# A change to a kernel

A Trainium2 kernel in raw Bass. Each change is traced through the code before it is run; then its result is given, and at the end why.

## The inputs

From the reference program:

~~~python
D_MODEL = 1024
BATCH = 1
SEQ = 512
DEPTH = 2
N_MIXERS = 2
N_ATTN_LAYERS = (DEPTH + 1) // 2
N_RWKV_LAYERS = DEPTH // 2
HEAD_DIM = 64
N_HEADS = D_MODEL // HEAD_DIM
N_META = 16
BLOCK = 128
D_FF = ((-(-8 * D_MODEL // 3)) + 255) // 256 * 256
DECAY_LORA = max(32, int(round(1.8 * D_MODEL ** 0.5 / 32)) * 32)
AAA_LORA = max(32, int(round(1.8 * D_MODEL ** 0.5 / 32)) * 32)
MV_LORA = max(32, int(round(1.3 * D_MODEL ** 0.5 / 32)) * 32)
GATE_LORA = max(32, int(round(0.6 * D_MODEL ** 0.8 / 32)) * 32)
RMS_EPS = 1e-6
GN_EPS = 64e-5
L2_EPS = 1e-12
kernel_name = 'hybrid_stickbreak_rwkv7_block'
_drawn_inputs = setup_inputs
def setup_inputs(seed: int = 0) -> dict:
    key = jax.random.key(seed)
    ks = jax.random.split(key, 32)
    D, H, N, F = D_MODEL, N_HEADS, HEAD_DIM, D_FF
    NA, NR = N_ATTN_LAYERS, N_RWKV_LAYERS
    def nrm(k, shape, scale):
        return jax.random.normal(k, shape, jnp.float32) * scale
    return {
        'x': nrm(ks[0], (BATCH, SEQ, D), 1.0),
        'meta_tokens': nrm(ks[1], (N_META, D), 1.0),
        'attn_norm': 1.0 + nrm(ks[2], (NA, D), 0.05),
        'w_qkv': nrm(ks[3], (NA, D, 3 * D), D ** -0.5),
        'w_o_attn': nrm(ks[4], (NA, D, D), D ** -0.5),
        'rwkv_norm': 1.0 + nrm(ks[5], (NR, D), 0.05),
        'rwkv_mu': jax.random.uniform(ks[6], (NR, 6, D), jnp.float32),
        'w_rkv': nrm(ks[7], (NR, 3, D, D), D ** -0.5),
        'w_o_rwkv': nrm(ks[8], (NR, D, D), D ** -0.5),
        'w0': jax.random.uniform(ks[9], (NR, D), jnp.float32, minval=-6.5, maxval=-1.5),
        'w1': nrm(ks[10], (NR, D, DECAY_LORA), D ** -0.5),
        'w2': nrm(ks[11], (NR, DECAY_LORA, D), DECAY_LORA ** -0.5),
        'a0': nrm(ks[12], (NR, D), 0.1),
        'a1': nrm(ks[13], (NR, D, AAA_LORA), D ** -0.5),
        'a2': nrm(ks[14], (NR, AAA_LORA, D), AAA_LORA ** -0.5),
        'v0': 1.0 + nrm(ks[15], (NR, D), 0.1),
        'v1': nrm(ks[16], (NR, D, MV_LORA), D ** -0.5),
        'v2': nrm(ks[17], (NR, MV_LORA, D), MV_LORA ** -0.5),
        'g1': nrm(ks[18], (NR, D, GATE_LORA), D ** -0.5),
        'g2': nrm(ks[19], (NR, GATE_LORA, D), GATE_LORA ** -0.5),
        'k_k': 0.85 + nrm(ks[20], (NR, D), 0.05),
        'k_a': 1.0 + nrm(ks[21], (NR, D), 0.05),
        'r_k': nrm(ks[22], (NR, H, N), 0.1),
        'ln_x_w': 1.0 + nrm(ks[23], (NR, D), 0.05),
        'ln_x_b': nrm(ks[24], (NR, D), 0.01),
        'ffn_norm': 1.0 + nrm(ks[25], (DEPTH, D), 0.05),
        'w_ffn_in': nrm(ks[26], (DEPTH, D, 2 * F), D ** -0.5),
        'w_ffn_out': nrm(ks[27], (DEPTH, F, D), F ** -0.5),
        'final_norm': 1.0 + nrm(ks[28], (D,), 0.05),
    }
def setup_inputs(seed=0):
    import zlib
    import numpy as np
    out = dict(_drawn_inputs(seed))
    spreads = {}
    factors = {'w1': 2.951,
     'w2': 2.902,
     'a0': 3.776,
     'v0': 72.452,
     'k_k': 2.712,
     'ln_x_w': 2.853,
     'ln_x_b': 8.0,
     'v1': 2.739,
     'v2': 2.753}
    for name, (base, spread) in spreads.items():
        noise = np.random.default_rng([zlib.crc32(name.encode()), seed]).standard_normal(out[name].shape)
        drawn = base * np.exp(spread * noise) if base else spread * noise
        out[name] = jnp.asarray(drawn.astype(out[name].dtype))
    for name, factor in factors.items():
        out[name] = (out[name] * factor).astype(out[name].dtype)
    return out
~~~

## The kernel

This version passes the check below. Parts that the changes do not touch are left out, as marked.

~~~python
import math
import concourse.bass as bass
from concourse import mybir
from concourse.alu_op_type import AluOpType as ALU
from contextlib import ExitStack
F32 = mybir.dt.float32
F32R = mybir.dt.float32r
BF16 = mybir.dt.bfloat16
ACT = mybir.ActivationFunctionType
ds = bass.ds
P = 128
D = 1024
# ... lines 13 to 20 left out
H = 16
# ... lines 22 to 26 left out
C = 64
CHUNKS = -(-T // C)
TP = CHUNKS * C
# ... lines 30 to 50 left out
def setup(nc, d, ctx):
# ... lines 52 to 54 left out
    k.sb = lambda name, shape, dt=F32: ctx.enter_context(nc.sbuf_tensor(name, shape, dt))
# ... lines 56 to 71 left out
    k.psg = ctx.enter_context(nc.psum_tensor("psg", [P, 4, 512], F32))
# ... lines 73 to 112 left out
def halves(k, j):
    return k.psg[:, 2 * j:2 * j + 2, 0:k.half]
# ... lines 115 to 120 left out
PIECES = [(0, 0, 512, 0, META), (1, 0, 400, 1, 128), (1, 400, 32, 0, 0), (2, 0, 272, 2, 256), (2, 272, 144, 3, 384),
# ... lines 122 to 129 left out
def piece_cols(n, skip=0):
    bank, col, width, _, _ = PIECES[n]
    return slice(BANK_AT[bank] + col + skip, BANK_AT[bank] + col + width)
class Attention:
# ... lines 134 to 170 left out
    def banks(self, i):
        k = self.k
        if i == 0:
            return k.psg[:, 0, 0:HALF], k.psg[:, 1, 0:HALF]
        return k.psg[:, 3, 0:HALF], k.psx[:, 3, 0:HALF]
    def scores(self, hp, which):
        banks, width, _ = NEAR[which]
        return (self.k.psg, self.k.psx)[hp][:, banks, 0:width]
# ... lines 179 to 199 left out
    def scalar(self, act):
# ... lines 201 to 255 left out
        for p in range(PAIRS):
# ... lines 257 to 278 left out
            nc.scalar.activation(b.o_hi[:, p, META:T], k.psg[:, 0, :], ACT.Copy)
            nc.scalar.activation(b.o_hi[:, p, 0:META], k.psg[:, 1, 0:META], ACT.Copy).then_inc(self.ohi_r.h, 1)
# ... lines 281 to 283 left out
    def vector(self, dve):
# ... lines 285 to 342 left out
        nc.vector.tensor_copy(k.vec[:, 0, :], k.psg[:, 3, 0:KT])
        nc.vector.tensor_copy(k.res[:, :, 0:META], k.psg[:, 2, 0:P].rearrange("p (m t) -> p m t", t=META))\
# ... lines 345 to 355 left out
        nc.vector.tensor_copy(flat(k.vec[:])[:, KT:], k.psg[:, 2, P + KT:P + len(VECTORS) * KT])
# ... lines 357 to 362 left out
        for p in range(PAIRS):
# ... lines 364 to 387 left out
            nc.vector.tensor_copy(b.vtok[:, 0:4, :], k.psg[:, 0, :].rearrange("p (g f) -> p g f", g=4))
            nc.vector.tensor_copy(b.vtok[0:META, 4, :], k.psg[0:META, 1, 0:P]).then_inc(self.vt_r.h, 1)
# ... lines 390 to 393 left out
            nc.vector.tensor_tensor(b.o_lo[:, p, 0:META], k.psg[:, 1, 0:META], b.o_hi[:, p, 0:META].bitcast(F32), ALU.subtract)
            nc.vector.tensor_tensor(b.o_lo[:, p, META:T], k.psg[:, 0, :], b.o_hi[:, p, META:T].bitcast(F32),
# ... lines 396 to 448 left out
    def tensor(self, pe, out):
        k, b, nc = self.k, self.b, self.k.nc
        mm = nc.tensor.matmul
# ... lines 452 to 461 left out
        def products(i, t, c):
            j, out = i % 2, self.banks(i)[c]
            hi, lo = k.x_hi[:, t, c * HALF:c * HALF + HALF], k.x_lo[:, t, c * HALF:c * HALF + HALF]
            for n, (w, x) in enumerate(((k.w_hi[j], hi), (k.w_hi[j], lo), (k.w_lo[j], hi))):
                done = mm(out, w[:, t, :], x, start=t == 0 and n == 0, stop=t == KT - 1 and n == 2)
# ... lines 467 to 476 left out
        def z(p):
# ... lines 478 to 483 left out
            for bank, col, width, key, t0 in PIECES:
                if key == 2:
                    self.wait_freed(pe, 3 * p + 1)
                for hp, ps in enumerate((k.psg, k.psx)):
                    rows = slice(HD * hp, HD * hp + HD)
                    mm(ps[:, bank, col:col + width], b.kk[rows, key * P:key * P + P], b.q[rows, t0:t0 + width],
                       start=col == 0, stop=True, skip_group_check=True)
            for hp, ps in enumerate((k.psg, k.psx)):
                for bank, col, width, key, t0 in PIECES[:3]:
                    skip = t0 - key * P
                    size = min(width, P - skip)
                    mm(ps[:, bank, col:col + size], b.ident_b[:], b.neg[:, 0, skip:skip + size], start=False, stop=True,
                       skip_group_check=True)
                bank, col, width, key, t0 = PIECES[5]
                mm(ps[:, bank, col:col + width], b.ident_b[:], b.neg[:, 0, 0:width], start=False, stop=True,
                   skip_group_check=True)
                (bank, _, first, _, _), (_, _, width, _, _) = PIECES[3:5]
                both = flat(ps[:])[:, bank * 512:bank * 512 + 2 * first].rearrange("p (a w) -> p a w", w=first)[:, :, 0:P]
                done = mm(both, b.ident_b[:], b.neg[:], start=False, stop=True, skip_group_check=True)
                done.then_inc(self.z_d.h, 1)
        def own_block(p, hp):
            ps = (k.psg, k.psx)[hp]
            pe.wait_ge(self.rlo_near.h, 2 * p + hp + 1)
            pe.wait_ge(self.rlo_far.h, 2 * p + hp + 1)
            for bank, (at, end) in enumerate(zip(BANK_AT, BANK_AT[1:] + [SCORES])):
                for r in (b.rest_hi[hp], b.rest_lo[hp]):
                    mm(ps[:, bank, 0:end - at], b.tri[:], r[:, at:end], start=False, stop=True, skip_group_check=True)
        def later_blocks(p, hp):
            ps = (k.psg, k.psx)[hp]
            pe.wait_ge(self.slo_r.h, 2 * p + hp + 1)
            for a, c in ((0, 1), (1, 3), (3, 4), (4, 5)):
                bank, col, width, key, t0 = PIECES[a]
                _, _, width2, _, t2 = PIECES[c]
                at, cols = col + t2 - t0, piece_cols(c)
                for r in (b.sum_hi[hp], b.sum_lo[hp]):
                    done = mm(ps[:, bank, at:at + width2], b.minus[:], r[:, cols.start - 512:cols.stop - 512], start=False,
                              stop=True, skip_group_check=True)
            done.then_inc(self.later_d.h, 1)
        def turn_v(p):
            self.wait_freed(pe, 3 * p + 2)
            pe.wait_ge(self.att_r.h, 4 * p + 2)
            for g in range(5):
                size = P if g < 4 else META
                out = k.psg[:, 0, g * P:g * P + P] if g < 4 else k.psg[0:META, 1, 0:P]
                done = nc.tensor.transpose(out, b.v[:, g * P:g * P + size], k.ident[:])
            done.then_inc(self.vt_d.h, 1)
        def values(p):
            pe.wait_ge(self.vt_r.h, p + 1)
            pe.wait_ge(self.att_r.h, 4 * p + 4)
            for a, (bank, col, width, key, t0) in enumerate(PIECES):
                for hp in range(2):
                    rows = slice(HD * hp, HD * hp + HD)
                    if a != 2:
                        mm(k.psg[rows, 0, t0 - META:SEQ], b.vtok[:, key, rows], b.att[hp][:, piece_cols(a)], start=a == 0,
                           stop=a == 5, skip_group_check=True)
            for hp in range(2):
                rows = slice(HD * hp, HD * hp + HD)
                at = piece_cols(2).start
                done = mm(k.psg[rows, 1, 0:META], b.vtok[:, 0, rows], b.att[hp][:, at:at + META], start=True, stop=True,
# ... lines 543 to 546 left out
        for m in range(KT):
            nc.tensor.transpose(k.psg[:, 2, m * META:m * META + META], b.tok[0:META, 0, m * P:m * P + P],
                                k.ident[0:META, 0:META])
        nc.tensor.transpose(k.psg[:, 3, 0:KT], b.rows[0:KT, 0, :], k.ident[0:KT, 0:KT]).then_inc(self.first_d.h, 1)
# ... lines 551 to 554 left out
        for t in range(KT + lag):
# ... lines 556 to 567 left out
            if t == KT:
                pe.wait_ge(self.acc_r.h, KT - 1)
                for c in range(2):
                    mm(k.psx[:, c, 0:HALF], k.ones[:], b.acc[:, c * HALF:c * HALF + HALF], start=True, stop=False)
                pe.wait_ge(self.sq_r.h, KT)
                for c in range(2):
                    done = mm(k.psx[:, c, 0:HALF], k.ones[:], b.sq[(KT - 1) % 2][:, c * HALF:c * HALF + HALF], start=False,
# ... lines 575 to 579 left out
        nc.tensor.transpose(k.psg[:, 2, P:2 * P], b.rows[:, 0, :], k.ident[:])
        nc.tensor.transpose(k.psg[:, 2, 2 * P:2 * P + left], b.rows[0:left, 1, :], k.ident[0:left, 0:left])\
# ... lines 582 to 637 left out
def unit_products(k, pe, u, rows, spans, x_hi, x_lo, first, last):
    j = u % 2
    for c, (at, size) in enumerate(spans):
        for t in rows:
            hi, lo = x_hi[:, t, at:at + size], x_lo[:, t, at:at + size]
            for n, (w, x) in enumerate(((k.w_hi[j], hi), (k.w_hi[j], lo), (k.w_lo[j], hi))):
                done = k.nc.tensor.matmul(k.psg[:, 2 * j + c, 0:size], w[:, t, :], x,
# ... lines 645 to 648 left out
class Mlp:
# ... lines 650 to 673 left out
    def psum(self, j):
        return self.k.psg[:, 2 * j:2 * j + len(self.spans), 0:self.size]
    def bank(self, i, c):
        k = self.k
        if self.n == 0 and i < 2:
            return (k.psx[:, c, 0:HALF] if i else (k.psg, k.psx)[c][:, 3, 0:HALF])
        return k.psg[:, 2 * ((self.u0 + i) % 2) + c, 0:self.size]
# ... lines 681 to 747 left out
    def vector(self, dve, b):
# ... lines 749 to 771 left out
        def residual(i, m):
            self.wait_done(dve, i)
            if self.n == 0 and i == 0:
                row = k.res[:, m, :]
                nc.vector.tensor_tensor(row[:, 0:HALF], row[:, 0:HALF], self.bank(i, 0), ALU.add)
                nc.vector.tensor_tensor(row[:, HALF:T], row[:, HALF:T], self.bank(i, 1), ALU.add).then_inc(self.freed(i), 1)
# ... lines 778 to 784 left out
        def residual_half(i, m, c):
            self.wait_done(dve, i)
            row = k.res[:, m, c * HALF:c * HALF + HALF]
            nc.vector.tensor_tensor(row, row, self.bank(i, c), ALU.add).then_inc(self.freed(i), 1)
# ... lines 789 to 865 left out
    def tail_scalar(self, act, b):
# ... lines 867 to 880 left out
        nc.scalar.activation(b.rs4[:], k.psg[:, 1, 0:2 * GROUPS].rearrange("p (g o) -> p g o", o=2)[:, :, 0], ACT.Ln,
# ... lines 882 to 942 left out
    def tail_sums(self, pe, b):
        k = self.k
        pe.wait_ge(self.acc_r.h, 2 * KT - 1)
        for g in range(GROUPS):
            at = META + g * P
            k.nc.tensor.matmul(k.psg[:, 1, 2 * g:2 * g + 2], b.acc[:, at:at + P], k.ones[:, 0:2], start=g == 0, stop=True,
                               skip_group_check=True)
        pe.wait_ge(self.sq_r.h, 2 * KT)
        for g in range(GROUPS):
            at = META + g * P
            done = k.nc.tensor.matmul(k.psg[:, 1, 2 * g:2 * g + 2], b.sq[(KT - 1) % 2][:, at:at + P], k.ones[:, 0:2],
# ... lines 954 to 979 left out
    def tensor(self, pe, b):
# ... lines 981 to 986 left out
        def products(i, rows, x_hi, x_lo, count, spans=None):
            return unit_products(k, pe, self.u0 + i, rows, spans or self.spans, x_hi, x_lo, 0, count - 1)
# ... lines 989 to 1041 left out
    def part(self, pe, i, t, x_hi, x_lo, count, c):
# ... lines 1043 to 1045 left out
        for n, (w, x) in enumerate(((k.w_hi[j], hi), (k.w_hi[j], lo), (k.w_lo[j], hi))):
            done = k.nc.tensor.matmul(self.bank(i, c), w[:, t, :], x, start=t == 0 and n == 0,
                                      stop=t == count - 1 and n == 2)
# ... lines 1049 to 1166 left out
class Front:
# ... lines 1168 to 1315 left out
    def sync(self, sp):
        k, r = self.k, self.r
        for i in range(2, FRONT_UNITS):
# ... lines 1319 to 1323 left out
            if i == 3:
                sp.wait_ge(self.rs_r.h, 2)
                sp.dma_start(r.kk_in[:, :, PAD:TP], k.v_first).then_inc(self.vf_in.h, 16)
                sp.dma_start(k.res_kept, k.res[:]).then_inc(self.spilled.h, 16)
    def scalar(self, act):
# ... lines 1329 to 1353 left out
        def r_evict(m):
            i = R_UNITS[m]
            self.wait_done(act, i)
            nc.scalar.activation(r.rr[:, m, C:TP], k.psg[:, 2 * ((self.u0 + i) % 2), :], ACT.Copy)\
# ... lines 1358 to 1362 left out
        def k_evict(m):
            act.wait_ge(self.v_step.h, 3 * m + 3)
            evict(r.kk_in, K_UNITS, m)
        def square(m):
# ... lines 1367 to 1369 left out
            nc.scalar.activation(r.sq[m % 2][:].rearrange("p (a b) -> p a b", a=2), real(r.kk_in, m), ACT.Square,
                                 scale=vcol(k, 'k_k')(m))
            nc.scalar.activation(r.sq_hi[m % 2][:].rearrange("p (a b) -> p a b", a=2), real(r.kk_in, m), ACT.Square,
# ... lines 1373 to 1484 left out
        nc.scalar.activation(r.ghid_hi[:], r.ghid[:], ACT.Copy).then_inc(self.gh_hi.h, 1)
# ... lines 1486 to 1503 left out
        nc.scalar.activation(r.ch.w_inv[:], r.gs[:, :, 0:C], ACT.Exp, scale=-DECAY).then_inc(r.ch.exps.h, 1)
        r_evict(6)
        r_evict(7)
    def vector(self, dve):
# ... lines 1508 to 1515 left out
        def v_evict(m):
            first, out = r.kk_in[:, m, PAD:TP], r.vv[:, m, PAD:TP]
# ... lines 1518 to 1530 left out
        def key_unit(m):
            dve.wait_ge(self.spread_d.h, m + 1)
            nc.vector.scalar_tensor_tensor(real(r.xn, m), real(r.kk_in, m), vcol(k, 'k_k')(m),
# ... lines 1534 to 1536 left out
            nc.vector.tensor_tensor(real(r.kk_in, m), real(r.kk_in, m), r.ka[m % 2].rearrange("p (a b) -> p a b", a=2),
# ... lines 1538 to 1623 left out
        square_low(5)
        mixed(*range(40, 48))
        self.weights_lo(dve, 21)
        square_low(6)
        lowered(40, 42, 44, 46)
        square_low(7)
        hidden_low(3, LORA['a'][2], halves(k, (self.u0 + A1) % 2), self.freed(A1))
        self.weights_lo(dve, 22)
        dve.wait_ge(self.sums_d.h, KT)
        nc.vector.tensor_scalar(r.n16[:].rearrange("p (a b) -> p a b", a=2), k.psx[0:2 * HALVES, 0:2, 0:HALF], 1e-24,
                                None, ALU.max).then_inc(self.norm_r.h, 1)
        self.weights_lo(dve, 23)
        running(4)
        running(5)
        self.weights_lo(dve, 24)
        dve.wait_ge(self.norm_r.h, 2)
        nc.vector.reciprocal(r.n16[:], r.n16[:]).then_inc(self.norm_r.h, 1)
        self.weights_lo(dve, 25)
        low = slice(HALVES, 2 * HALVES)
        dve.wait_ge(self.norm_r.h, 4)
        nc.vector.tensor_tensor(r.n_split[low, :], r.n16[low, :], r.n_split[low, :].bitcast(F32),
                                ALU.subtract).then_inc(self.norm_r.h, 1)
        running(6)
        running(7)
        self.weights_lo(dve, 26)
        dve.wait_ge(self.gh_hi.h, 1)
        nc.vector.tensor_tensor(r.ghid_lo, r.ghid[:, 0, :], r.ghid_hi[:, 0, :].bitcast(F32), ALU.subtract)
        for at in (G_REST, 3 * G_REST):
            part = slice(at, at + G_REST)
            nc.vector.tensor_tensor(r.ghid_hi[part, 1, :], r.ghid[part, 1, :], r.ghid_hi[part, 1, :].bitcast(F32), ALU.subtract)
        key_unit(0)
        key_unit(1)
        self.weights_lo(dve, 27)
        key_unit(2)
        key_unit(3)
        self.weights_lo(dve, 28)
        key_unit(4)
        key_unit(5)
        self.weights_lo(dve, 29)
        key_unit(6)
        key_unit(7)
        nc.vector.memset(r.ch.w_ext[:, :, 0:1], 1.0).then_inc(self.v_step.h, 1)
        dve.wait_ge(self.v_step.h, 3 * KT + 1)
        dve.wait_ge(r.ch.exps.h, 1)
# ... lines 1668 to 1673 stand in the diff
        at = VECTORS.index(('mu', 0))
        nc.gpsimd.tensor_scalar(r.omu[:], k.vec[:, at:at + 6, :], -1.0, 1.0, ALU.mult, ALU.add).then_inc(self.const_r.h, 1)
        nc.gpsimd.tensor_scalar(r.omka[:], k.vec[:, n, :], -1.0, 1.0, ALU.mult, ALU.add)
        nc.gpsimd.memset(r.heads[:], 0.0).then_inc(k.pads.h, 1)
        pool.wait_ge(k.pads.h, 1)
        nc.gpsimd.memset(r.heads[0:HD, 0:HD], 1.0)
        nc.gpsimd.memset(r.heads[HD:P, HD:P], 1.0).then_inc(k.pads.h, 1)
        pool.wait_ge(k.pads.h, 2)
        pick, put = r.pick_raw, r.put_raw
        nc.gpsimd.memset(pick[:], 1.0).then_inc(k.pads.h, 1)
        nc.gpsimd.memset(put[:], 1.0).then_inc(k.pads.h, 1)
        pool.wait_ge(k.pads.h, 4)
        n = 4
        for part in (slice(0, HALVES), slice(HALVES, 2 * HALVES)):
            for base, sign in ((0, 1), (HD - 1, -1)):
                nc.gpsimd.affine_select(out=pick[:, :, part], in_=pick[:, :, part], compare_op=ALU.is_ge, fill=0.0, base=base,
                                        pattern=[[2 * HD * sign, KT], [-HD * sign, HALVES]],
                                        channel_multiplier=sign).then_inc(k.pads.h, 1)
                pool.wait_ge(k.pads.h, n + 1)
                nc.gpsimd.affine_select(out=put[part], in_=put[part], compare_op=ALU.is_ge, fill=0.0, base=base,
                                        pattern=[[2 * HD * sign, KT], [sign, P]],
                                        channel_multiplier=-HD * sign).then_inc(k.pads.h, 1)
                pool.wait_ge(k.pads.h, n + 2)
                n += 2
        nc.gpsimd.tensor_copy(r.pick[:], pick[:]).then_inc(k.pads.h, 1)
        nc.gpsimd.tensor_copy(r.put[:], put[:]).then_inc(k.pads.h, 1)
        chunk_masks(k, r.ch, pool)
        pool.wait_ge(self.rs_r.h, 1)
        nc.gpsimd.memset(r.xn[:, :, 0:1], 0.0).then_inc(self.pads_r.h, 1)
        pool.wait_ge(self.rs_r.h, 2)
        nc.gpsimd.memset(r.reset[:], 1.0).then_inc(k.pads.h, 1)
        pool.wait_ge(k.pads.h, 15)
        nc.gpsimd.memset(r.reset[:].rearrange("p (c t) -> p c t", t=C)[:, :, 0:1], 0.0)
        for t in (r.aa, r.vv, r.kk_in, r.gs):
            if t is r.gs:
                pool.wait_ge(self.small_d.h, 1)
            nc.gpsimd.memset(t[:, :, 0:PAD], 0.0).then_inc(self.pads_r.h, 1)
        pool.wait_ge(self.mix_r.h, 7 * KT)
        nc.gpsimd.memset(r.xn[:, :, 0:PAD], 0.0).then_inc(self.pads_r.h, 1)
        for m in range(KT):
            pool.wait_ge(self.kk_r.h, 2 * m + 1)
            pool.wait_ge(self.ka_r.h, m + 1)
            done = nc.gpsimd.tensor_tensor(r.aa[:, m, PAD:TP], r.aa[:, m, PAD:TP], r.xn[:, m, PAD:TP], ALU.mult)
        done.then_inc(k.pads.h, 1)
        pool.wait_ge(k.pads.h, 16)
        pool.wait_ge(r.ch.exps.h, 1)
# ... lines 1720 to 1726 stand in the diff
            u = self.u0 + i
            pe.wait_ge(k.lo_ready[u % 2].h, u // 2 + 1)
            pe.wait_ge(k.psum_free[u % 2].h, u // 2 + 1)
            return u % 2
        def row_products(i, n, c, beside=None, each=3):
            j, t = (self.u0 + i) % 2, n % KT
            hi, lo = self.dest(n)
            at, size = self.spans(n)[c]
            for a, (w, x) in enumerate(((k.w_hi[j], hi), (k.w_hi[j], lo), (k.w_lo[j], hi))):
                done = nc.tensor.matmul(k.psg[:, 2 * j + c, 0:size], w[:, t, :], x[:, at:at + size],
                                        start=t == 0 and a == 0, stop=t == KT - 1 and a == 2)
                if beside is not None and a % each == each - 1:
                    beside()
            if t == KT - 1 and c == len(self.spans(n)) - 1:
                done.then_inc(k.unit_done[j].h, 1)
        def unit(i, first):
            begin(i)
            for c in range(len(self.spans(first))):
                for t in range(KT):
                    row_products(i, first + t, c)
        def unit_by_rows(i, first):
            begin(i)
            for t in range(KT):
                self.wait_low(pe, first + t)
                for c in range(len(self.spans(first))):
                    row_products(i, first + t, c)
        def second_begin(i):
            u = self.u0 + i
            pe.wait_ge(k.lo_ready[u % 2].h, u // 2 + 1)
            pe.sem_inc(k.psum_free[u % 2].h, 1)
        def second_row(i, which, m):
            j = (self.u0 + i) % 2
            s = KT * which + m
            if s >= 2:
                pe.wait_ge(self.turn_r.h, s - 1)
            for half in range(2):
                cols = slice(half * HALF, half * HALF + HALF)
                parts = (k.w_hi[j],) if i == V2 else (k.w_hi[j], k.w_lo[j])
                for w in parts:
                    done = nc.tensor.matmul(k.psx[:, 2 * (m % 2) + half, 0:HALF], w[:, m, :], r.hid_s[:, cols],
                                            start=w is parts[0], stop=w is parts[-1])
            done.then_inc(self.turn_d.h if m < KT - 1 else k.unit_done[j].h, 1)
        def unit_beside(i, first, s, which):
# ... lines 1770 to 1854 left out
        unit(K_UNITS[7], MIX_K)
        head_sums(5)
        unit_by_rows(A1, MIX_A)
        head_sums(6)
        unit_by_rows(R_UNITS[0], MIX_R)
        head_sums(7)
        self.wait_freed(pe, A1)
        pe.wait_ge(self.norm_r.h, 1)
        unit_beside(R_UNITS[1], MIX_R, A2, 2)
        unit(R_UNITS[2], MIX_R)
        unit(R_UNITS[3], MIX_R)
        spread(0, 1)
        unit(R_UNITS[4], MIX_R)
        spread(2, 3)
        unit(R_UNITS[5], MIX_R)
        spread(4, 5)
        unit(R_UNITS[6], MIX_R)
        spread(6, 7)
        unit(R_UNITS[7], MIX_R)
def chunk_masks(k, ch, pool):
    nc = k.nc
    fills = [(ch.incl, 1.0), (ch.strict, 1.0), (ch.eye, 0.0), (ch.first_t, 1.0), (ch.first_s, 1.0)]
    fills += [(e, 1.0) for e in ch.cross]
    for t, value in fills:
        nc.gpsimd.memset(t[:], value).then_inc(ch.mk.h, 1)
    n = len(fills)
    pool.wait_ge(ch.mk.h, n)
    for hp in range(2):
        rows = slice(C * hp, C * hp + C)
        steps = [(ch.incl[rows, :], ALU.is_ge, 0.0, 0, [[1, C]], -1),
                 (ch.strict[rows, :], ALU.is_gt, 0.0, 0, [[1, C]], -1),
                 (ch.eye[rows, :], ALU.not_equal, 1.0, 0, [[1, C]], -1),
                 (ch.first_t[rows, :], ALU.is_equal, 0.0, 0, [[-2, C // 2]], 1),
                 (ch.first_s[rows, :], ALU.is_equal, 0.0, -1, [[-2, C // 2]], 1)]
        for e, mask in enumerate(ch.cross):
            w = 2 ** (e + 1)
            view = mask[rows, :].rearrange("p (g w) -> p g w", w=w)
            steps.append((view, ALU.is_ge, 0.0, 0, [[-2 * w, C // (2 * w)], [0, w]], 1))
            steps.append((view, ALU.is_ge, 0.0, w - 1, [[2 * w, C // (2 * w)], [0, w]], -1))
        for view, op, fill, base, pattern, by in steps:
            nc.gpsimd.affine_select(out=view, in_=view, compare_op=op, fill=fill, base=base, pattern=pattern,
                                    channel_multiplier=by).then_inc(ch.mk.h, 1)
            n += 1
            pool.wait_ge(ch.mk.h, n)
# ... lines 1899 to 1904 stand in the diff
    return t.rearrange("p m (g two w) -> p m g two w", two=2, w=w)[:, :, :, odd, :]
def chunk_stage(k, r, g2, wo):
    nc = k.nc
    with ExitStack() as tmp:
        below, spent, above = Area(nc, k.low_base, k.w_base), Area(nc, k.w_base, k.high_base), Area(nc, r.first_end, r.kept)
        def sb(name, shape, dt=F32):
            return (below if name in BELOW else spent if name in SPENT else above).tile(name, shape, dt)
        ch = r.ch
        ch.state = sb("state", [P, KT, C])
        ar, bkt = [ch.ar0, sb("ar1", [P, KT, 2, C])], [sb(f"bkt{q}", [P, KT, 2, C]) for q in range(2)]
        uv, arm = ([sb(f"{n}{q}", [P, H, C]) for q in range(2)] for n in ("uv", "arm"))
        xt, av = ([sb(f"{n}{q}", [P, KT, C]) for q in range(2)] for n in ("xt", "av"))
        w_end = [sb(f"w_end{q}", [P, KT, 1]) for q in range(2)]
        bk, akm = ch.bk, sb("akm", [P, H, C])
        low, xs, wt = (sb(n, [P, KT, C]) for n in ("low", "xs", "wt"))
        vc = sb("vc", [P, KT, 2, C])
        quarter = sb("quarter", [P, KT, HC])
        half_unit = KT * C // P
        turned = [k.raw[n // 2][:, (n % 2) * half_unit:(n % 2 + 1) * half_unit, :].rearrange("p a (b c) -> p (a b) c", c=C)
                  for n in range(4)]
        exps = ch.exps
        (vc_r, wend_r, ar_r, bk_r, lps, low_r, tb_d, bkt_r, tv_d, uvv_r, quad, arm_r, av_d, av_r, eye_r, xt_r, xs_r,
         x_step, t_d, t_r, quarter_r, dx_d, w_d, wt_r, u_d, u_r, y_d, y_r, s_d, s_step, state_r, settled, ones_r, zero_r) = (
            k.sem("c_" + n) for n in (
                "vcopied", "w_end", "ar", "bk", "lproduct", "low", "bk_turned", "bkt", "v_turned", "uv_v", "quad",
                "arm", "av_done", "av", "eye", "xt", "xs", "x_step", "t_done", "t", "quarter", "dx", "w_done", "w", "u_done",
                "u", "y_done", "y", "s_done", "s_step", "state", "settled", "first_set", "zeroed"))
        bank = [k.psg[:, n, :].rearrange("p (m c) -> p m c", c=C) for n in range(4)]
        bank += [k.psx[:, n, :].rearrange("p (m c) -> p m c", c=C) for n in range(4)]
        a_ps, l_ps, wy_ps, s_ps = bank[1], bank[3], bank[3], bank[6]
        dt_ps, dx_ps, t_ps = (k.psg[:, n, 0:KT * HC].rearrange("p (m c) -> p m c", c=HC) for n in range(3))
        first_s_ps, first_t_ps = (k.psx[:, n, 0:KT * HC].rearrange("p (m c) -> p m c", c=HC) for n in (2, 3))
        pair_ps, u_ps = k.psx[:, 0:2, :], k.psx[:, 2:4, :]
        heads = [(h, h // 2, slice(HD * (h % 2), HD * (h % 2) + HD)) for h in range(H)]
        def across(rows):
            return slice(P - C - rows.start, P - rows.start)
        levels = LEVELS - 1
        first_levels = (META - 1).bit_length() - 1
        def levels_of(n):
            return first_levels if n == 0 else levels
        def level_count(n, e):
            return e + 1 if n == 0 else levels * n + (first_levels - levels + e + 1)
        def t_count(n, e):
            return e + 1 if n == 0 else (levels - 1) * n + (first_levels - levels + e + 2)
# ... lines 1949 to 1965 left out
        with nc.Block() as block:
# ... lines 1967 to 1978 left out
            def _(act):
                def decays(n):
                    nc.scalar.activation(ch.w_ext[:, :, 1:C + 1], chunk(r.gs, n), ACT.Exp, scale=DECAY)
                    nc.scalar.activation(ch.w_inv[:], chunk(r.gs, n), ACT.Exp, scale=-DECAY).then_inc(exps.h, 1)
# ... lines 1983 to 2043 left out
            def _(pool):
                def products(n):
# ... lines 2046 to 2048 left out
                    nc.gpsimd.tensor_tensor(bk[:, :, 0, :], chunk(r.aa, n), ch.w_inv[:], ALU.mult)
                    nc.gpsimd.tensor_tensor(bk[:, :, 1, :], chunk(r.kk_in, n), ch.w_inv[:], ALU.mult).then_inc(bk_r.h, 1)
# ... lines 2051 to 2145 left out
                            nc.vector.scalar_tensor_tensor(wt[:], wy_ps, -1.0, av[q][:], ALU.mult, ALU.subtract)\
                                .then_inc(wt_r.h, 1)
                        else:
                            nc.vector.tensor_scalar(wt[:], av[q][:], -1.0, None, ALU.mult).then_inc(wt_r.h, 1)
                        if not prep:
                            for j in range(2):
                                unit_lo(k, dve, u0 + j, KT)
                    if prep:
                        next_xt(n, p, 0)
                        next_xs(n, 0)
                        next_t(n, 1)
                        next_xt(n, p, 1)
                        next_xs(n, 1)
                        keys(n, 0)
                        next_t(n, 2)
                        reads(n, p, 0)
                        if c == -1:
                            products(n + 1, q)
                        next_xt(n, p, 2)
                        next_xs(n, 2)
                        if levels_of(n) == levels:
                            next_t(n, 3)
                        keys(n, 1)
                        if levels_of(n) == levels:
                            next_xt(n, p, 3)
                            next_xs(n, 3)
                        reads(n, p, 1)
                    if chain and prep:
                        dve.wait_ge(s_d.h, c + 1)
                        nc.vector.tensor_tensor(ch.state[:], ch.state[:], s_ps, ALU.add).then_inc(s_step.h, 1)
                        dve.wait_ge(s_step.h, c + 1)
                        dve.wait_ge(wend_r.h, c + 1)
                        nc.vector.tensor_tensor(ch.state[:], ch.state[:], w_end[q][:].broadcast_to([P, KT, C]),
                                                ALU.mult).then_inc(state_r.h, 1)
                    if ahead and c >= 0:
                        products(n + 1, q)
                    if prep and levels_of(n) == levels:
                        next_xt(n, p, levels - 1)
                products(0, 0)
                dve.wait_ge(zero_r.h, len(turned) + 1)
                steps(dve, step)
            @block.tensor
            def _(pe):
# ... lines 2189 to 2194 stand in the diff
                        pe.wait_ge(bk_r.h, n)
                    if n > 1:
                        if n > 2:
                            pe.wait_ge(y_r.h, n - 2)
                        pe.wait_ge(s_step.h, n - 1)
                        pe.wait_ge(gate_r.h, n - 1)
                    settle()
                    for m in range(KT):
                        for h, _, rows in heads[2 * m:2 * m + 2]:
                            mm(first_t_ps[rows, m, :], bk[rows, m, 0, :], block_cols(ar[p][rows, m, 0, :], 1, 1)
                               .rearrange("p g w -> p (g w)"), start=True, stop=True)
                        for h, _, rows in heads[2 * m:2 * m + 2]:
                            mm(first_s_ps[across(rows), m, :], ar[p][rows, m, 0, :], block_cols(bk[rows, m, 0, :], 1, 0)
                               .rearrange("p g w -> p (g w)"), start=True, stop=True)
                        for h, _, rows in heads[2 * m:2 * m + 2]:
                            last = mm(l_ps[rows, m, :], ar[p][rows, m, 0, :], bk[rows, m, 0, :], start=True, stop=True)
                    last.then_inc(lps.h, 1)
                def turn_bk(n):
                    if n:
                        pe.wait_ge(arm_r.h, 2 * n)
                    for m in range(KT):
                        last = nc.tensor.transpose(pair_ps[:, m // 4, (m % 4) * P:(m % 4) * P + P],
                                                   bk[:, m, :, :].rearrange("p a c -> p (a c)"), k.ident[:])
                    last.then_inc(tb_d.h, 1)
                def turn_v(n):
                    pe.wait_ge(vc_r.h, n + 1)
                    pe.wait_ge(bkt_r.h, n + 1)
                    settle()
                    for m in range(KT):
                        last = nc.tensor.transpose(pair_ps[:, m // 4, (m % 4) * P:(m % 4) * P + P],
                                                   vc[:, m, :, :].rearrange("p a c -> p (a c)"), k.ident[:])
                    last.then_inc(tv_d.h, 1)
                def quads(n, p, half, parts=(0, 1)):
                    if half == 0 and parts[0] == 0:
                        pe.wait_ge(uvv_r.h, n + 1)
                    elif half == 1 and parts[0] == 0:
                        pe.wait_ge(arm_r.h, 2 * n + 1)
                    first = half * KT + parts[0] * KT // 2
                    size = P if n else C
                    for h, m, rows in heads[first:first + len(parts) * KT // 2]:
                        last = mm(pair_ps[:, h % 2, (m % 4) * P:(m % 4) * P + size],
                                  bk[rows, m, :, :].rearrange("p a c -> p (a c)"),
                                  ar[p][rows, m, :, :].rearrange("p a c -> p (a c)")[:, 0:size], start=True, stop=True)
                    if parts[-1] == 1:
                        last.then_inc(quad.h, 1)
                def a_v(n, p):
# ... lines 2241 to 2243 left out
                    for h, m, rows in heads:
                        last = mm(a_ps[rows, m, :], akm[C:P, at(h), :], uv[p][C:P, at(h), :], start=True, stop=True)
                    last.then_inc(av_d.h, 1)
                def times_x(n, p, e, beside=None):
# ... lines 2248 to 2253 left out
                    for m in range(KT):
# ... lines 2255 to 2257 left out
                        for h, _, rows in heads[2 * m:2 * m + 2]:
                            to = across(rows)
                            if e == levels - 1:
                                last = mm(t_ps[to.start:to.start + HC, m, :], low[rows, m, 0:HC], xt[p][rows, m, HC:C],
                                          start=True, stop=True)
                            else:
                                last = mm(t_ps[to, m, :].rearrange("p (g w) -> p g w", w=w), low[rows, m, :],
                                          block_cols(xt[p][rows, m, :], w, 1), start=True, stop=True)
                    last.then_inc(t_d.h, 1)
                def x_times(n, e):
# ... lines 2268 to 2274 left out
                    for m in range(KT):
                        for h, _, rows in heads[2 * m:2 * m + 2]:
                            at_x = across(rows)
                            if e == levels - 1:
                                low_rows, at_x = slice(rows.start, rows.start + HC), slice(at_x.start, at_x.start + HC)
                                last = mm(dt_ps[low_rows, m, :], xs[at_x, m, 0:HC], quarter[at_x, m, :], start=True, stop=True)
                            else:
                                last = mm(dt_ps[rows, m, :].rearrange("p (g w) -> p g w", w=w), xs[at_x, m, :],
                                          block_cols(turned[e][at_x, m, :], w, 1), start=True, stop=True)
                        if e < levels_of(n) - 1:
                            for h, _, rows in heads[2 * m:2 * m + 2]:
                                at_x = across(rows)
                                if e == levels - 2:
                                    last = mm(dx_ps[at_x, m, 0:w], turned[e][at_x, m, :], xs[at_x, m, 0:w],
                                              start=True, stop=True)
                                else:
                                    last = mm(dx_ps[at_x, m, :].rearrange("p (g w) -> p g w", w=w), turned[e][at_x, m, :],
# ... lines 2292 to 2295 left out
                        pe.wait_ge(state_r.h, c)
                        if not prep:
                            pe.wait_ge(y_r.h, c - 1)
                        settle()
                def w_product(c, q, m, rows):
                    done = mm(wy_ps[rows, m, :], ar[q][rows, m, 0, :], ch.state[rows, m, :], start=True, stop=True)
                    if m == KT - 1 and rows.start:
                        done.then_inc(w_d.h, 1)
                def chain_u(c, q):
                    pe.wait_ge(wt_r.h, c + 1)
                    settle()
                    for h, m, rows in heads:
                        last = mm(u_ps[0:C, h % 2, m * C:m * C + C], xt[q][rows, m, :], wt[rows, m, :], start=True,
                                  stop=True)
                    last.then_inc(u_d.h, 1)
                def y_state_product(c, q, m, rows):
                    mm(wy_ps[rows, m, :], ch.state[rows, m, :], ar[q][rows, m, 1, :], start=m == 0, stop=True,
                       skip_group_check=True)
                def chain_y(c, q):
                    pe.wait_ge(u_r.h, c + 1)
                    for h, m, rows in heads:
                        last = mm(wy_ps[rows, m, :], uv[q][:, at(h), :], arm[q][:, at(h), :], start=False, stop=True,
                                  skip_group_check=True)
                    last.then_inc(y_d.h, 1)
                def chain_s(c, q):
                    if c == 0:
                        pe.wait_ge(u_r.h, 1)
                    for h, m, rows in heads:
                        last = mm(s_ps[rows, m, :], bkt[q][:].rearrange("p m a c -> p m (a c)")[:, m, rows],
                                  uv[q][:, at(h), :], start=True, stop=True)
                    last.then_inc(s_d.h, 1)
                def gate(m, j):
                    if m == 0 and j == 0:
                        pe.wait_ge(g_split.h, 2)
                    if j == 1:
                        mm(gate_ps, r.g_hi[:, 1, m, :], r.ghid_hi[:, 1, META:T], start=False, stop=True,
                           skip_group_check=True).then_inc(gate_d.h, 1)
                        return
                    for a, (w, x) in enumerate(((r.g_hi[:, 0], r.ghid_hi[:, 0]), (r.g_hi[:, 0], r.ghid_lo), (r.g_lo, r.ghid_hi[:, 0]))):
                        mm(gate_ps, w[:, m, :], x[:, META:T], start=a == 0, stop=False, skip_group_check=True)
                def step(c, q, chain, prep, ahead):
                    n, p = c + 1, 1 - q
                    w = (lambda m, rows: w_product(c, q, m, rows)) if c > 0 else None
                    y_state = (lambda m, rows: y_state_product(c, q, m, rows)) if c > 0 else None
# ... lines 2340 to 2351 stand in the diff
                    if chain:
                        if not prep:
                            pe.wait_ge(gate_r.h, KT)
                        chain_u(c, q)
# ... lines 2356 to 2362 stand in the diff
                        for h, m, rows in heads:
                            y_state(m, rows)
# ... lines 2365 to 2378 stand in the diff
                        gate(c, 1)
                    if prep:
# ... lines 2381 to 2386 stand in the diff
def rwkv_arrays(k):
    names = ('r', 'k', 'v', 'w', 'a', 'g')
    r = State()
    r.mus = {n: vcol(k, 'mu', i) for i, n in enumerate(names)}
    r.heads, r.omka, r.omu = k.heads, k.omka, k.omu
    r.ch = State()
    r.ch.mk = k.sem("chunk_masks")
    r.ch.incl, r.ch.strict, r.ch.eye, r.ch.first_t, r.ch.first_s, r.ch.cross = (
        k.incl, k.strict, k.eye, k.first_t, k.first_s, k.cross)
    area = Area(k.nc, k.high_base, SBUF_END)
    r.base = area.at = -(-area.at // 32) * 32
    r.gs, r.aa, r.rr, r.xn, r.vv, r.kk_in = (area.tile(n, [P, KT, TP]) for n in ("gs", "aa", "rr", "xn", "vv", "kk_in"))
    r.free = area.at
    first = Area(k.nc, r.free, SBUF_END)
    r.ch.exps = k.sem("c_exps")
    r.ch.w_ext, r.ch.w_inv = first.tile("w_ext", [P, KT, C + 1]), first.tile("w_inv", [P, KT, C])
    r.ch.bk, r.ch.ar0 = first.tile("bk", [P, KT, 2, C]), first.tile("ar0", [P, KT, 2, C])
    r.first_end = first.at
    r.tmp = [r.aa[:, q, PAD:TP] for q in range(AHEAD)]
    hid_base = -(-area.at // 32) * 32
    r.hid = area.tile("hid", [P, T])
    r.reset = area.tile("reset", [P, TP])
    r.sq_base = -(-area.at // 32) * 32
    r.sq = [area.tile(f"kk_sq{q}", [P, T]) for q in range(2)]
    n_base = -(-area.at // 32) * 32
    r.n16 = area.tile("key_norm", [2 * HALVES, T])
    r.sq_hi, r.sq_lo = ([k.nc.alloc_sbuf_tensor_at(f"kk_sq_{n}{q}", [P, T], F32R, offset=at) for q, at in enumerate(bases)]
                        for n, bases in (("hi", (hid_base, n_base)), ("lo", (r.sq_base, r.sq_base + 4 * T))))
    r.n_split = k.nc.alloc_sbuf_tensor_at("key_norm_split", [2 * HALVES, T], F32R, offset=r.sq_base)
    r.put_base = area.at
    r.put_raw = area.tile("put_raw", [2 * HALVES, KT, P])
    r.put = k.nc.alloc_sbuf_tensor_at("put", [2 * HALVES, KT, P], F32R, offset=-(-r.put_base // 32) * 32)
    r.pick_raw = k.nc.alloc_sbuf_tensor_at("pick_raw", [P, KT, 2 * HALVES], F32, offset=k.pick_base)
    kept = Area(k.nc, area.at, SBUF_END)
    r.ghid = kept.tile("ghid", [P, 2, T])
    r.kept = kept.at - 8 * T
    r.ghid_hi = k.nc.alloc_sbuf_tensor_at("ghid_hi", [P, 2, T], F32R, offset=-(-kept.at // 32) * 32)
    r.hid_s = kept.tile("hid_s", [P, T], F32R)
    r.ghid_lo = k.nc.alloc_sbuf_tensor_at("ghid_lo", [P, T], F32R, offset=r.kept)[:]
    late = Area(k.nc, kept.at, SBUF_END)
    unit = 4 * KT * P
    r.small_raw = [late.tile("v1_raw", [P, KT, 32]), late.tile("w1_raw", [P, KT, C])]
    r.small_hi = [k.nc.alloc_sbuf_tensor_at(f"{n}1_hi", [P, KT, P], F32R, offset=at) for n, at in (("v", r.base), ("w", r.kept))]
    r.small_lo = [k.nc.alloc_sbuf_tensor_at(f"{n}1_lo", [P, KT, P], F32R, offset=at)
# ... lines 2431 to 2444 left out
class Output:
    def __init__(self, k, r):
# ... lines 2447 to 2450 left out
        self.center, self.bonus, self.var = ((k.psx[:, 0, :], k.psx[:, 3, :]), (k.psx[:, 1, :], k.psg[:, 1, :]),
                                             (k.psx[:, 2, :], k.psg[:, 3, :]))
# ... lines 2453 to 2478 left out
    def vector(self, dve):
        k, r, nc = self.k, self.r, self.k.nc
        lnw, lnb, rk = vcol(k, 'ln_x_w'), vcol(k, 'ln_x_b'), vcol(k, 'r_k')
        def product(m):
            if m >= 2:
                dve.wait_ge(self.sums_d.h, m - 1)
            nc.vector.scalar_tensor_tensor(self.prod[m % 2], r.rr[:, m, self.late], rk(m), r.kk_in[:, m, self.late], ALU.mult,
# ... lines 2486 to 2523 left out
    def tensor(self, pe, out):
        k, r, nc = self.k, self.r, self.k.nc
        mm = nc.tensor.matmul
        def head_sums(m):
# ... lines 2528 to 2531 left out
            mm(self.center[q], r.center, r.xn[:, m, self.late], start=True, stop=True)
            pe.wait_ge(self.prod_r.h, m + 1)
            mm(self.bonus[q], r.heads[:], self.prod[q], start=True, stop=True).then_inc(self.sums_d.h, 1)
        def variance(m):
# ... lines 2536 to 2539 left out
            mm(self.var[q], r.heads[:], self.sq[q], start=True, stop=True).then_inc(self.var_d.h, 1)
# ... lines 2541 to 2570 left out
~~~

## The check

Each version is built for the chip and then run in the instruction-level simulator with its race detector on. The run must end, and the outputs must be finite and agree with the reference within bounds. A version can fail by a data race, a semaphore race, a deadlock, NaN or inf, wrong values, a read of memory that it has not written, or a refusal by the build. The simulator fills memory that was never written with NaN and refuses most reads of bytes that still belong to an earlier tile.

## Change 1, to the kernel above

~~~diff
--- before.py
+++ after.py
@@ -1668,6 +1668,7 @@
         dve.wait_ge(self.pads_r.h, 6)
         dve.wait_ge(self.kk_r.h, 2 * KT)
         nc.vector.tensor_tensor(r.ch.ar0[:, :, 0, :], r.xn[:, :, 0:C], r.ch.w_ext[:, :, 0:C], ALU.mult)
+        nc.vector.tensor_tensor(r.ch.bk[:, :, 1, :], r.kk_in[:, :, 0:C], r.ch.w_inv[:], ALU.mult)
     def gpsimd(self, pool):
         k, r, nc = self.k, self.r, self.k.nc
         n = VECTORS.index(('k_a', 0))
@@ -1720,7 +1721,6 @@
         pool.wait_ge(self.sums_d.h, KT)
         pool.wait_ge(self.kk_r.h, 2 * KT)
         nc.gpsimd.tensor_tensor(r.ch.bk[:, :, 0, :], r.aa[:, :, 0:C], r.ch.w_inv[:], ALU.mult)
-        nc.gpsimd.tensor_tensor(r.ch.bk[:, :, 1, :], r.kk_in[:, :, 0:C], r.ch.w_inv[:], ALU.mult)
     def tensor(self, pe, second_sums):
         k, r, nc = self.k, self.r, self.k.nc
         def begin(i):
@@ -1899,6 +1899,7 @@
 BELOW = ('bkt0', 'low', 'wt', 'quarter', 'vc', 'uv0', 'arm0', 'xt0', 'xt1', 'av0', 'av1', 'w_inv', 'w_end0', 'w_end1')
 SPENT = ('ar1', 'uv1', 'arm1', 'bkt1', 'akm', 'xs')
 HC = C // 2
+HALF_BANK = 256
 def block_cols(t, w, odd):
     return t.rearrange("p (g two w) -> p g two w", two=2, w=w)[:, :, odd, :]
 def block_cols_of_pairs(t, w, odd):
@@ -2189,6 +2190,10 @@
                 mm = nc.tensor.matmul
                 def settle():
                     pe.sem_inc(settled.h, 1)
+                def keep(count, bank):
+                    for i in range(count):
+                        mm(k.psg[:, bank, HALF_BANK:2 * HALF_BANK], r.ghid_hi[:, 0, 0:P],
+                           r.ghid_hi[:, 0, HALF_BANK:2 * HALF_BANK], start=True, stop=True)
                 def l_products(n, p):
                     if n:
                         pe.wait_ge(ar_r.h, n)
@@ -2340,12 +2345,18 @@
                     if prep:
                         l_products(n, p)
                         turn_bk(n)
+                        if c < 0:
+                            keep(8, 2)
                     if c > 0:
                         begin_w(c, prep)
                     if prep:
                         times_x(n, p, 0, w)
                         turn_v(n)
+                        if c < 0:
+                            keep(4, 0)
                         x_times(n, 0)
+                        if c < 0:
+                            keep(8, 2)
                     else:
                         for h, m, rows in heads:
                             w(m, rows)
@@ -2356,7 +2367,10 @@
                     if prep:
                         times_x(n, p, 1, y_state)
                         quads(n, p, 0, (0,))
+                        keep(4 if c < 0 else 2, 0)
                         x_times(n, 1)
+                        if c < 0:
+                            keep(4, 2)
                         quads(n, p, 0, (1,))
                         times_x(n, p, 2)
                     else:
@@ -2365,14 +2379,17 @@
                     if c > 0:
                         chain_y(c, q)
                     if prep:
+                        keep(6 if c < 0 else 2, 0)
                         x_times(n, 2)
                         if levels_of(n) == levels:
                             quads(n, p, 1, (0,))
                             times_x(n, p, 3)
                             quads(n, p, 1, (1,))
+                            keep(2, 0)
                             x_times(n, 3)
                         else:
                             quads(n, p, 1)
+                            keep(10, 2)
                     if chain and prep:
                         chain_s(c, q)
                         gate(c, 0)
@@ -2381,6 +2398,8 @@
                         if levels_of(n) == levels:
                             times_x(n, p, levels - 1)
                         a_v(n, p)
+                        if c < 0:
+                            keep(8, 2)
                         if levels_of(n) == levels:
                             x_times(n, levels - 1)
                 steps(pe, step)
~~~

### Trace

1. The diff, hunk by hunk.
 - `Front.vector`: adds a VectorE product into `r.ch.bk[:, :, 1, :]`, [128, 8, 64], from `r.kk_in` and `r.ch.w_inv`.
 - `Front.gpsimd`: removes that same product.
 - Constant `HALF_BANK = 256`.
 - `keep(count, bank)`: `count` matmuls into `psg[:, bank, 256:512]` from `r.ghid_hi[:, 0, ...]`, `start=True`.
 - `step`, first half: `keep(8, 2)`, `keep(4, 0)`, `keep(8, 2)`, all for `c < 0`.
 - Around level 1: `keep(4 or 2, 0)`, and `keep(4, 2)` for `c < 0`.
 - Around levels 2 and 3: `keep(6 or 2, 0)`, `keep(2, 0)`, and `keep(10, 2)` in the else branch.
 - After `a_v`: `keep(8, 2)` for `c < 0`.

2. Moved product, its inputs. Does VectorE see finished `kk_in`, pads and `w_inv`? `dve.wait_ge(r.ch.exps.h, 1)` follows ACT's `w_inv` Exp, which carries that increment. `pads_r >= 6` is all six pad memsets: one for `xn[:, :, 0:1]`, four in the loop over `aa, vv, kk_in, gs`, one for `xn`'s PAD columns. `kk_r >= 2 * KT` = 16 is the same count the GpSimd product waited for. All three waits stand before the new line, so program order is not what carries the read of VectorE's own `kk_in` writes.

3. Moved product, the bytes it overwrites. GpSimd also had `sums_d >= KT`. Taking `r.free` as 0 with tight packing: `w_ext` 0 to 2080, `w_inv` to 4128, `bk` to 8224. On the other side: `hid` to 2112, `reset` to 4416, two `kk_sq` tiles to 8640; `sq_lo` and `n_split` sit from `sq_base`. So `bk` lies on the end of `reset`, on the two `kk_sq` tiles, on `sq_lo`, on `n_split` and on `small_lo[1]`, which also sits from `sq_base`.
 - `sq_lo`, and the `kk_sq` tiles and `small_lo[1]` used before it: TensorE's head sums end at `sums_d`, and VectorE already executed `dve.wait_ge(self.sums_d.h, KT)` before `n16`.
 - `n_split`: the `spread` matmuls; each `key_unit(m)` waits `spread_d >= m + 1`, so `key_unit(7)` covers all eight.
 - `reset`: the `running` body is left out. Its eight calls precede on VectorE, with many instructions and semaphore waits between; VectorE's queue is strict FIFO, and the later `v_step` wait covers a later VectorE memset.
 The removed GpSimd wait is therefore matched.

4. Moved product, its readers and its neighbour writer. GpSimd writes `bk[:, :, 0, :]` concurrently: offsets m*512 to +256 against m*512+256 to +512. These bytes are disjoint. TensorE reads the second half in `turn_bk(0)`, with no semaphore for n = 0. `l_products(0)` already reads VectorE-written `ar0` behind `if n:`, also with no semaphore, so the end of Front's block must order VectorE before the chunk block; the code between the blocks is not printed. The new write precedes the same block end. All operands are F32, start at partition 0 and have shape [128, 8, 64], legal for VectorE.

5. `keep`, operands. `ghid_hi` is [P, 2, 528] F32R. ACT's `activation(r.ghid_hi[:], r.ghid[:], ACT.Copy)` writes the whole tile; VectorE later rewrites only index 1. Index 0 columns 0:128 and 256:512 are thus written, meta columns included. `hid_s` overlays those bytes, but its `second_row` readers run in Front, and `gate` reads `ghid_hi` through step c = 7, so it is the live tile. The stationary is 128 columns and the moving 256. The output is 256 fp32, 1 KiB, inside one 2 KiB bank. TensorE may write there, and the data are finite.

6. `keep`, the accumulate bits. The Trainium skill's PSUM page says a first matmul clears the bits of the whole bank on the quadrants written. Is a group open in bank 0 or 2? `dt_ps` is bank 0 columns 0:256 and `t_ps` bank 2 columns 0:256; every product printed there is `start=True, stop=True`. The open groups are `wy_ps` (psg 3) and `gate_ps`. The definition of `gate_ps` is left out, but it is 512 columns wide, and `l_products` waits `gate_r` before touching psx 2, psx 3 and psg 3, while the last `chain_u` waits it before psx 2 and 3. Psx 3 fits, and `s_ps` in psx 2 has its own `s_step`. Moreover `gate(c, 1)` directly follows `gate(c, 0)`, with no `keep` between. No partial sum is reset.

7. Bank 2 against the reader of `t_ps`. TensorE writing a bank that another engine reads is a collision even at disjoint columns. Trip c = -1, n = 0, three levels:
 - `keep(8, 2)` after `turn_bk`: nothing in this block has yet filled `t_ps`.
 - `keep(8, 2)` after `x_times(0, 0)`: that call multiplies by `turned[0]`, the evicted `t_ps`. Its wait lines are left out, yet a read of all `turned[0]` needs the eviction finished, and `t_count(0, 0)` = 1 names that count. The bank is idle.
 - `keep(4, 2)` after `x_times(0, 1)`: same, count 2.
 - `keep(10, 2)` after `x_times(0, 2)`: count 3. No `times_x` follows for n = 0, so the last `keep(8, 2)` is in the same state.
 The next `t_ps` reader must wait on a later `times_x`, whose increment follows every `keep`, matmuls completing in program order.

8. Bank 0 against the reader of `dt_ps`, which is `next_xt`.
 - `keep(4, 0)` before `x_times(0, 0)`: `dt_ps` has not been written in this block.
 - After `times_x(n, p, 1)`: it reads `xt[p]` as updated by `next_xt(n, p, 0)`, for all eight m. Reading the new `xt` means that bank 0 has been read.
 - Before `x_times(n, 2)`: `times_x(n, p, 2)` needed `next_xt` level 1.
 - Before `x_times(n, 3)`: `times_x(n, p, 3)` needed level 2.
 Middle trip, n = 4: the previous chunk's `next_xt(3, p, 4)` comes at the end of VectorE's step, before `next_xt(4, p, 0)` on the same engine, so the first `keep(2, 0)` is behind both. While `t_ps` is being read, only bank 0 is filled. In the last step `prep` is false and no `keep` runs.

9. TensorE against itself: could a full-array `keep` overlap a 64-row product into the same bank? `keep` uses all row groups, so the following product shares its rows. The skill describes concurrency for different row or column groups, of which `keep` uses all, and in-order completion.

10. `keep` carries no semaphore and assigns no `last`, so increments stay attached to the original products and every target is unchanged. No cycle of waits is created.

11. Weighed up, no fault is found. The riskiest access is `keep(…, 0)` placed between `times_x` and `x_times`, where VectorE might still read `dt_ps`; `times_x` reading `xt[p]`, which `next_xt` produces from `dt_ps`, closes it, although the exact wait is in left-out lines. The forecast is that the version will pass.

Verdict before the run: it passes the check (chance of passing: 87 in 100).

### Result

The version passed the check. It also gave the right result on a Trainium2 chip.

## Why change 1 passed

A near version failed with a data race:

~~~text
PsumBankConflict: PSUM bank conflict (core 0): DVE READ(psg) and the earlier PE WRITE(psg) both use PSUM bank 2, partitions 0-31, and nothing orders them: the earlier instruction is PE instruction #6713 and engine DVE is only synchronized with PE instructions through #6701.
Prior Instruction I-11594 :  PE Matmult out=[dt.float32@psg_set+1280:[[2048, 128], [1, 256]]] in=[dt.float32r@ghid_hi_101_set+256:[[1056, 128], [1, 256]], dt.float32r@ghid_hi_101_set:[[1056, 128], [1, 128]]] start_tensor_calc=True stop_tensor_calc=True tile_size=(128, 128) tile_position=(0, 0) 
[cut]
~~~

From that version to this one (the hunks that bear on the fault; 2 others are left out):

~~~diff
--- before.py
+++ after.py
@@ -2191,7 +2191,7 @@
                 def settle():
                     pe.sem_inc(settled.h, 1)
-                def keep(count):
+                def keep(count, bank):
                     for i in range(count):
-                        mm(k.psg[:, 2 * (i % 2), HALF_BANK:2 * HALF_BANK], r.ghid_hi[:, 0, 0:P],
+                        mm(k.psg[:, bank, HALF_BANK:2 * HALF_BANK], r.ghid_hi[:, 0, 0:P],
                            r.ghid_hi[:, 0, HALF_BANK:2 * HALF_BANK], start=True, stop=True)
                 def l_products(n, p):
@@ -2354,8 +2354,8 @@
                         turn_v(n)
                         if c < 0:
-                            keep(4)
+                            keep(4, 0)
                         x_times(n, 0)
                         if c < 0:
-                            keep(8)
+                            keep(8, 2)
                     else:
                         for h, m, rows in heads:
@@ -2368,8 +2368,8 @@
                         times_x(n, p, 1, y_state)
                         quads(n, p, 0, (0,))
-                        keep(4 if c < 0 else 2)
+                        keep(4 if c < 0 else 2, 0)
                         x_times(n, 1)
                         if c < 0:
-                            keep(4)
+                            keep(4, 2)
                         quads(n, p, 0, (1,))
                         times_x(n, p, 2)
@@ -2380,5 +2380,5 @@
                         chain_y(c, q)
                     if prep:
-                        keep(6 if c < 0 else 2)
+                        keep(6 if c < 0 else 2, 0)
                         x_times(n, 2)
                         if levels_of(n) == levels:
@@ -2386,9 +2386,9 @@
                             times_x(n, p, 3)
                             quads(n, p, 1, (1,))
-                            keep(2)
+                            keep(2, 0)
                             x_times(n, 3)
                         else:
                             quads(n, p, 1)
-                            keep(10)
+                            keep(10, 2)
                     if chain and prep:
                         chain_s(c, q)
~~~

The easiest place to break is a `keep` between a `times_x` and the `x_times` that consumes it. There VectorE is evicting `t_ps`, psg bank 2, while TensorE runs on. The line that keeps it right is `mm(k.psg[:, bank, HALF_BANK:2 * HALF_BANK], ...)` with bank 0 passed there and bank 2 only after an `x_times`, or where `t_ps` is idle. `x_times` multiplies by `turned[e]`, so the eviction is over by then. `times_x` multiplies by `xt[p]`, so bank 0's `dt_ps` has been read.

The near version wrote `2 * (i % 2)`, so every second matmul of every `keep` went to bank 2. Its message shows that write: `psg_set+1280` is 2 × 512 + 256, bank 2 from column 256. VectorE reads the same bank, ordered with TensorE only through #6701, while the write is #6713. Likely the read is the eviction of `t_ps` and #6713 a `keep` before `x_times`; the message does not say which call.

The Trainium skill's PSUM page states the rule: a TensorE write and a VectorE read of one bank and quadrant collide even at disjoint columns, so the upper half of a bank is no shelter. The message names only the bank and the partitions, not the columns of the read.

The trace in hindsight. The forecast was right. Steps 7 and 8 decided it: each `keep` was set against the reader of its own bank, and "While `t_ps` is being read, only bank 0 is filled" is exactly what the near version violated. One phrase is wrong: step 3 speaks of "The removed GpSimd wait", but `pool.wait_ge(self.sums_d.h, KT)` stays in `Front.gpsimd`; only the product moved away from behind it, and VectorE's own `sums_d` wait covers it, so the conclusion holds. Recounted: 1280 = 2 × 512 + 256; `ghid_hi` rows of 2 × 528 = 1056 match the message; `bk` spans 4128 to 8224 against `reset` ending at 4416; six `pads_r` increments. Steps 7 and 8 rest on left-out waits in `x_times` and `times_x` and on the bodies of `next_t` and `next_xt`; step 6 guesses `gate_ps`; steps 3 and 4 rest on the left-out `running` body and on the block end. The pass settles these for the simulator.

To carry over. When filler matmuls are added beside real work, list for each call which engine may be reading the target bank at that point, and require a finished read of the whole bank, not merely of other columns.
